# A change to a kernel

A Trainium2 kernel in raw Bass. Each change is traced through the code before it is run; then its result is given, and at the end why.

## The inputs

From the reference program:

~~~python
D_MODEL = 2048
BATCH = 1
SEQ = 256
DEPTH = 1
RET_HEADS = 4
RET_QK_DIM = 64
RET_V_DIM = 128
RET_WIDTH = RET_HEADS * RET_V_DIM
RET_CHUNK = 128
RET_COLS = 2 * RET_HEADS * RET_QK_DIM + 2 * RET_WIDTH
RWKV_HEADS = 8
RWKV_HEAD_DIM = 64
RWKV_WIDTH = RWKV_HEADS * RWKV_HEAD_DIM
RWKV_DECAY_RANK = 96
RWKV_A_RANK = 96
RWKV_GATE_RANK = 256
RWKV_GN_EPS = 64e-5
RWKV_COLS = 3 * RWKV_WIDTH + RWKV_DECAY_RANK + RWKV_A_RANK + RWKV_GATE_RANK
MOBA_HEADS = 8
MOBA_HEAD_DIM = 128
MOBA_WIDTH = MOBA_HEADS * MOBA_HEAD_DIM
MOBA_BLOCK = 256
MOBA_TOPK = 3
MOBA_Q_CHUNK = 32
MOBA_COLS = 3 * MOBA_WIDTH
NEG_INF = -1e30
MIX_WIDTH = RET_WIDTH + RWKV_WIDTH + MOBA_WIDTH
IN_COLS = RET_COLS + RWKV_COLS + MOBA_COLS
D_FF = 5632
CONV_WIDTH = 3
NORM_EPS = 1e-6
D_MIX = D_MODEL
D_FOURIER = D_MIX // 2
N_FOURIER_GROUPS = 4
FOURIER_GROUP = D_FOURIER // N_FOURIER_GROUPS
D_MLSTM = D_MIX - D_FOURIER
N_MLSTM_HEADS = 4
HEAD_V = D_MLSTM // N_MLSTM_HEADS
HEAD_QK = HEAD_V // 2
def setup_inputs(seed=0):
    out = dict(first_inputs(seed))
    for name, value in second_inputs(seed + 1).items():
        if name != "x":
            out[name + "_2"] = value
    return out
def setup_inputs(seed=0):
    import zlib
    import numpy as np
    out = dict(_drawn_inputs(seed))
    spreads = {}
    factors = {'rwkv_w_up': 8.0,
     'rwkv_a0': 8.0,
     'rwkv_k_k': 8.0,
     'rwkv_k_a': 8.0,
     'rwkv_ln_w': 8.0,
     'rwkv_ln_b': 8.0,
     'ffn_conv_b': 8.0,
     'norm_mix': 3.687,
     'norm_ffn': 3.528,
     'norm1_w_2': 8.0,
     'mlstm_norm_w_2': 28.191,
     'norm2_w_2': 8.0,
     'b_conv_2': 8.0,
     'norm_f_w_2': 7.708}
    for name, (base, spread) in spreads.items():
        noise = np.random.default_rng([zlib.crc32(name.encode()), seed]).standard_normal(out[name].shape)
        drawn = base * np.exp(spread * noise) if base else spread * noise
        out[name] = __import__('jax').numpy.asarray(drawn.astype(out[name].dtype))
    for name, factor in factors.items():
        out[name] = (out[name] * factor).astype(out[name].dtype)
    return out
~~~

## The kernel

This version passes the check below. Parts that the changes do not touch are left out, as marked.

~~~python
from contextlib import ExitStack, contextmanager
import numpy as np
import concourse.bass as bass
from concourse import mybir
F32 = mybir.dt.float32
F32R = mybir.dt.float32r
ALU = mybir.AluOpType
ACT = mybir.ActivationFunctionType
AX_X = mybir.AxisListType.X
P = 128
S = 256
D = 2048
KT = D // P
DFF = 5632
NFF = DFF // 512
SLAB = 1024
RING = 4
# ... lines 18 to 26 left out
DOWN_HALF = NFF * 4
B2 = B1_DOWN + 2 * DOWN_HALF
# ... lines 29 to 40 left out
NCOLS = _at
# ... lines 42 to 49 left out
N_KEPT = TABS["id64"][0] + TABS["id64"][1]
# ... lines 51 to 64 left out
    at = {}
# ... lines 66 to 71 left out
def rows_made(u):
# ... lines 73 to 77 left out
    at = {}
    for u, spot in zip(range(*units), spots):
# ... lines 80 to 91 left out
def tables():
    t = np.zeros((P, NTABS), np.float32)
    def put(name, a):
        at, n = TABS[name]
        t[:, at:at + n] = np.asarray(a, np.float64).reshape(P, n)
    i = np.arange(P)
    row, col = i[:, None], i[None, :]
# ... lines 99 to 125 left out
        self.n, self.i, self.per, self.last = {}, None, {}, None
    def up(self, sem):
        self.n[sem] = self.n.get(sem, 0) + 1
        v = self.n[sem]
        self.last = (sem, v if self.i is None else v + self.per.get(sem, 0) * self.i)
        return sem, 1
    @contextmanager
    def loop(self, eng, count, per):
        before = dict(self.n)
# ... lines 135 to 137 left out
        for sem in set(self.n) | set(per):
# ... lines 139 to 141 left out
        self.i, self.per, self.last = None, {}, None
class Semaphores:
    def __init__(self, nc, ctx):
        def new(name):
            return ctx.enter_context(nc.semaphore(name))
# ... lines 147 to 149 left out
        self.step = new("step")
# ... lines 151 to 176 left out
        self.f_abs = new("f_abs")
# ... lines 178 to 187 left out
        self.gates = new("gates")
# ... lines 189 to 194 left out
        self.gt_ready = new("gt_ready")
# ... lines 196 to 253 left out
        self.rows_made = new("rows_made")
# ... lines 255 to 264 left out
        self.slab_used = new("slab_used")
# ... lines 266 to 271 left out
        self.turned = new("turned")
        self.turned_out = new("turned_out")
        self.tx = new("tx")
        self.u_done = new("u_done")
        self.u_out = new("u_out")
        self.u_ready = new("u_ready")
        self.val_tap = new("val_tap")
# ... lines 279 to 284 stand in the diff
        self.y_full = new("y_full")
        self.y_gated = new("y_gated")
        self.y_out = new("y_out")
        self.y_ready = new("y_ready")
        self.yc = new("yc")
        self.yc_sq = new("yc_sq")
def build(nc, wstream, adastream, x_in, cols_in, conv_in, tabs_in, rw_in, wg_in, out):
    ctx = ExitStack()
    with ctx:
        sem = Semaphores(nc, ctx)
# ... lines 295 to 298 left out
        def sb(name, shape, dt=F32, offset=None):
            size = (int(np.prod(shape[1:])) * 4 + 31) // 32 * 32
            if offset is None:
                offset = base + used[0]
                used[0] += size
                assert used[0] <= total - 64, (name, used[0], total)
            t = nc.alloc_sbuf_tensor_at(name, shape, dt, offset=offset)
            return t, offset
        raw, _ = sb("raw", [P, RING, SLAB])
        whi, _ = sb("whi", [P, RING, SLAB], F32R)
        wlo, _ = sb("wlo", [P, RING, SLAB], F32R)
        hi_h, _ = sb("hi_h", [P, KT * S + 128], F32R)
        lo_h, _ = sb("lo_h", [P, KT * S + 128], F32R)
        hhi, mhi = (hi_h[:, a:a + KT * S].rearrange("p (k s) -> p k s", s=S) for a in (0, 32))
        hlo, mlo = (lo_h[:, a:a + KT * S].rearrange("p (k s) -> p k s", s=S) for a in (0, 32))
        gshi, gs_at = sb("gshi", [P, 2, 4, S], F32R)
        gslo, _ = sb("gslo", [P, 2, 4, S], F32R)
        ada_raw, _ = sb("ada_raw", [P, 2, 2048])
        acc, _ = sb("acc", [P, 2, 2, 256])
        cols, _ = sb("cols", [P, NCOLS])
        conv, _ = sb("conv", [P, 2, NFF, 32])
        modc, _ = sb("modc", [P, 192])
        cact, _ = sb("cact", [P, 32])
        tabs, _ = sb("tabs", [P, N_KEPT])
        colA, _ = sb("colA", [P, 16])
        mu1, _ = sb("mu1", [P, 20])
        cw, _ = sb("cw", [P, 32])
        small, _ = sb("small", [P, 256])
        rstd, _ = sb("rstd", [P, S])
        stat, _ = sb("stat", [P, 8])
# ... lines 329 to 335 stand in the diff
        bank = [psum[:, b, :] for b in range(8)]
        def tab(name):
            a, n = TABS[name]
            return tabs[:, a:a + n]
        def col(name, i, n=1):
            return cols[:, COLS[name] + i:COLS[name] + i + n]
        ident, ones, blk64 = tab("ident"), tab("ones"), tab("blk64")
        def page(i):
            if i < 15:
                return arena[:, i, :]
            if i < 19:
                return xT[:, 4 * (i - 15):4 * (i - 14), :].rearrange("p a s -> p (a s)")
            return gsf[:, i - 19, :]
# ... lines 349 to 354 left out
        def start_place(k, s):
            if k == 0:
                return ada_raw[:, s, :]
            return arena[:, 4 * k - 4 + 2 * s:4 * k - 2 + 2 * s, :].rearrange("p a n -> p (a n)")
# ... lines 359 to 380 left out
        scores = arena[:, 11:13, :].rearrange("p a n -> p (a n)")[:, 0:1536].rearrange("p (h n) -> p h n", n=384)
# ... lines 382 to 384 left out
        MOBA = [(7, 8, 9, 14), (10, 1, 5, 2)]
        MIXED1 = [13, 15, 14, 2]
        def rows(h):
            return slice(64 * h, 64 * h + 64)
        def pe_mix1(pe, st, mm, part, spot):
            def group(g, k0=0, k1=GS, kks=(0, 1)):
                assert st["slabs"] == g * GS + k0, (st["slabs"], g, k0)
                st["slabs"] = g * GS + k1 if kks[-1] == 1 else g * GS + k0
                part(g * GS, pair_of(g), k0, k1, "tok" if g in (G_TV, G_MV0, G_MV1) else None, None, kks)
# ... lines 394 to 396 left out
            def fill(n):
                for _ in range(n):
# ... lines 399 to 405 left out
            spot()
# ... lines 407 to 601 left out
            def moba_scores(n):
                q, k, _, _ = MOBA[n]
# ... lines 604 to 652 left out
        def act_mix1(act, copy, fn, his):
# ... lines 654 to 695 left out
            for n in range(8):
# ... lines 697 to 701 left out
                copy(halves(7 + n // 2)[:, n % 2, :], bank[(6, 4, 5)[n % 3]]).then_inc(sem.turned_out, 1)
            ahead = [G_TV * GS + 3]
# ... lines 704 to 706 left out
            for t in range(4):
# ... lines 708 to 711 left out
                for l in range(1, 6):
                    act.wait_ge(sem.u_done, 5 * t + l)
                    copy(UM, bank[4].rearrange("p (m t) -> p m t", t=P)).then_inc(sem.u_out, 1)
                    upto(f + 2 + l)
                act.wait_ge(sem.tx, t + 1)
                copy(WZ, bank[4].rearrange("p (m t) -> p m t", t=P), scale=-1.0).then_inc(sem.wz, 1)
                upto(f + 8)
                act.wait_ge(sem.qy, t + 1)
                copy(tiles(15)[:, t, :], bank[5][:, S:2 * S]).then_inc(sem.y_out, 1)
# ... lines 721 to 751 left out
            def moba_turned(n, h):
                act.wait_ge(sem.mo_turned, 4 * n + h + 1)
                copy(scores[:, h, :], bank[(6, 4, 5, 6)[h]][:, 0:384]).then_inc(sem.mo_pt, 1)
            def moba_out(n):
                act.wait_ge(sem.mo_values, n + 1)
                copy(page(MOBA[n][3]), flat(2)).then_inc(sem.mo_out, 1)
            def mixed_hi(k):
                act.wait_ge(*((sem.ret_out, 1), (sem.rw_out, 1), (sem.mo_out, 1), (sem.mo_out, 2))[k])
                copy(mhi[:, 4 * k:4 * k + 4, :], tiles(MIXED1[k])).then_inc(sem.mix_hi, 1)
# ... lines 761 to 782 left out
        def dve_mix1(dve, at, st, tt, ts, stt, unit_rows):
            V = nc.vector
            ts(mu1[:, 0:16], col("mu", 0, 16), -1.0, 1.0, ALU.mult, ALU.add).then_inc(*at.up(sem.step))
            ts(mu1[:, 16:20], col("k_a", 0, 4), -1.0, 1.0, ALU.mult, ALU.add).then_inc(*at.up(sem.mu1_ready))
            for e, g in enumerate(LEAVING):
# ... lines 788 to 790 left out
                for j in range(4):
                    c = 4 * g + j
                    t = tiles(g)[:, j, :]
                    stt(t[:, 1:S], pair(pair_of(g))[:, j, 0:S - 1], col("mu", c), t[:, 1:S], ALU.mult, ALU.add).then_inc(*at.up(sem.rw_mixed if j == 3 else sem.step))
            unit_rows()
            V.memset(page(12), 1.0).then_inc(*at.up(sem.step))
            one = at.last
            for j in range(4):
                ts(tiles(10)[:, j, :], tiles(1)[:, j, :], col("k_k", j), None, ALU.mult).then_inc(*at.up(sem.kk0 if j == 3 else sem.step))
            dve.wait_ge(*one)
            V.memset(page(12).rearrange("p (c s) -> p c s", s=64)[:, :, 0:1], 0.0).then_inc(*at.up(sem.step))
            dve.wait_ge(sem.lora_out, 1)
            ts(page(4), page(4), -EXP_HALF, None, ALU.mult).then_inc(*at.up(sem.step))
            dve.wait_ge(*at.last)
            V.tensor_tensor_scan(page(7), page(12), page(4), 0.0, ALU.mult, ALU.add).then_inc(*at.up(sem.cl))
            dve.wait_ge(*at.last)
            tt(page(4), page(7), page(4), ALU.subtract).then_inc(*at.up(sem.clx))
            unit_rows()
            dve.wait_ge(sem.lora_out, 2)
            for j in range(4):
                ts(tiles(12)[:, j, :], tiles(5)[:, j, :], col("k_a", j), mu1[:, 16 + j:17 + j], ALU.mult, ALU.add).then_inc(*at.up(sem.step))
# ... lines 812 to 816 left out
            for j in range(4):
                ts(tiles(13)[:, j, :], tiles(13)[:, j, :], col("r_k", j), None, ALU.mult).then_inc(*at.up(sem.rk_ready if j == 3 else sem.step))
            dve.wait_ge(sem.kk_sum, 1)
            ts(page(11), flat(2), 1e-24, None, ALU.max).then_inc(*at.up(sem.kk_ms))
# ... lines 821 to 825 left out
            V.reciprocal(page(11), page(11)).then_inc(*at.up(sem.step))
# ... lines 827 to 844 left out
            for t in range(4):
# ... lines 846 to 855 left out
                V.tensor_copy(XM[:, :, 64:128], bank[5][:, 0:S].rearrange("p (m v) -> p m v", v=64)).then_inc(*at.up(sem.step))
# ... lines 857 to 860 left out
                tt(TT, eye, MT, ALU.subtract).then_inc(*at.up(sem.step))
                dve.wait_ge(sem.mt_turned, t + 1)
                tt(TM, eye, bank[6].rearrange("p (m t) -> p m t", t=P), ALU.subtract).then_inc(*at.up(sem.t_ready))
                dve.wait_ge(*at.last)
                tt(MT, L1T, level(1), ALU.mult).then_inc(*at.up(sem.mt))
                for l in range(1, 6):
# ... lines 867 to 872 left out
                    if l < 5:
                        tt(TM, TM, bank[5].rearrange("p (m t) -> p m t", t=P), ALU.subtract).then_inc(*at.up(sem.step))
                    tt(TT, TT, bank[6].rearrange("p (m t) -> p m t", t=P), ALU.subtract).then_inc(*at.up(sem.t_ready))
# ... lines 876 to 878 left out
                for cc in range(2):
                    tt(FT[:, t, cc::2, :], bank[(6, 4)[cc]][:, 0:P].rearrange("p (b j) -> p b j", j=64),
                       tab("id64").unsqueeze(1).broadcast_to([P, 2, 64]), ALU.add).then_inc(*at.up(sem.f_out if cc else sem.step))
            pcv = pc[:].rearrange("p (t c) -> p t c", c=4)
            def decayed(c, src):
                tt(mstate[:, c % 2, :, :], src, pcv[:, :, c:c + 1].broadcast_to([P, 4, 64]), ALU.mult).then_inc(*at.up(sem.m_ready))
# ... lines 885 to 902 left out
            stt(page(15), flat(2), -1.0 / 64, page(15), ALU.mult, ALU.add).then_inc(*at.up(sem.yc))
            dve.wait_ge(sem.gn_var, 1)
            ts(page(4), flat(2), 1.0 / 64, 64e-5, ALU.mult, ALU.add).then_inc(*at.up(sem.gn_ms))
# ... lines 906 to 912 left out
            V.reciprocal(page(4), page(4)).then_inc(*at.up(sem.step))
# ... lines 914 to 916 left out
            ts(page(0), flat(2), 1.0 / P, EPS, ALU.mult, ALU.add).then_inc(*at.up(sem.ret_ms))
            def moba_bias(n):
                for h in range(4):
# ... lines 920 to 922 left out
                    stt(mscores[:, h, 0:P], alibi[:, P:S], slope, o[:, 0:P], ALU.mult, ALU.add).then_inc(*at.up(sem.step))
                    stt(mscores[:, h, P:P + S], alibi, slope, o[:, P:P + S], ALU.mult, ALU.add).then_inc(*at.up(sem.mo_biased))
                dve.wait_ge(*at.last)
                V.tensor_reduce(small[:, 0:4], mscores[:, :, 0:P], AX_X, ALU.max).then_inc(*at.up(sem.step))
                V.tensor_reduce(small[:, 4:8], mscores[:, :, P:P + S], AX_X, ALU.max).then_inc(*at.up(sem.step))
                dve.wait_ge(*at.last)
                ts(small[:, 0:8], small[:, 0:8], -1.0, None, ALU.mult).then_inc(*at.up(sem.mo_max))
            def moba_norm(n):
                dve.wait_ge(sem.mo_exp, n + 1)
                V.reciprocal(small[:, 8:16], small[:, 8:16]).then_inc(*at.up(sem.step))
                dve.wait_ge(*at.last)
                for h in range(4):
                    for ib in range(2):
                        s = mscores[:, h, P * ib:P + S * ib]
                        c = 8 + 4 * ib + h
                        ts(s, s, small[:, c:c + 1], None, ALU.mult).then_inc(*at.up(sem.mo_p if h == 3 and ib else sem.step))
# ... lines 939 to 942 left out
            for j in range(4):
                y = tiles(15)[:, j, :]
                ts(y, y, col("ln_w", j), col("ln_b", j), ALU.mult, ALU.add).then_inc(*at.up(sem.step))
# ... lines 946 to 952 left out
            V.reciprocal(page(0), page(0)).then_inc(*at.up(sem.step))
# ... lines 954 to 963 left out
            for k, pg in enumerate(MIXED1):
                dve.wait_ge(sem.mix_hi, k + 1)
                tt(mlo[:, 4 * k:4 * k + 4, :], tiles(pg), mhi[:, 4 * k:4 * k + 4, :].bitcast(F32),
                   ALU.subtract).then_inc(*at.up(sem.mix_split))
                if k == 0:
                    unit_rows()
        MQ, MK, MV, MU, MG, MY, MF = 0, 1, (2, 3), (4, 5), (6, 7), (8, 9), (10, 11)
        ORDER2 = ("q", "k", "v0", "u0", "v1", "u1", "g0", "g1")
        KEPT2 = {"q": MQ, "k": MK, "v0": MV[0], "v1": MV[1], "u0": MU[0], "u1": MU[1], "g0": MG[0], "g1": MG[1]}
# ... lines 973 to 984 stand in the diff
        pf0, pf1 = page(21)[:, 0:256], page(21)[:, 256:384]
        pb0, pb1 = page(21)[:, 384:512], page(21)[:, 512:768]
        PARTS = ((pf0, 0, slice(0, S), 0), (pf1, 1, slice(P, S), 0), (pb1, 1, slice(0, S), 1), (pb0, 0, slice(0, P), 1))
        inv = page(22)[:, 0:512]
# ... lines 989 to 995 stand in the diff
                if s == 3:
                    st["free"][g % 2] = (sem.kept, 10 + g)
                st["slabs"] = GS * g + 2 * s + 2
                if st["slabs"] in SPOTS2:
                    spot()
            halves_done = [3 * 2 * GS]
            def advance(n):
                for _ in range(n):
                    g, k = divmod(halves_done[0], 2 * GS)
                    part(B2 + g * GS, g % 2, k // 2, k // 2 + 1, "tok" if ORDER2[g][0] in "vu" else None, None, (k % 2,))
                    halves_done[0] += 1
                    st["slabs"] = halves_done[0] // 2
                    if k == 2 * GS - 1:
                        st["free"][g % 2] = (sem.kept, 10 + g)
                        spot()
            def head_scores(h):
# ... lines 1012 to 1020 left out
                for bk, row in ((5, row_m), (6, row_s)):
                    for d in range(2):
                        r = 32 * d + h
                        ins = mm(bank[bk][:, d * S:(d + 1) * S], ident[BOTH, r:r + 1].broadcast_to([64, P]), row[BOTH, :],
# ... lines 1025 to 1033 left out
            def head_values(h):
# ... lines 1035 to 1037 left out
                for t in range(2):
                    ch = slice((h % 2) * S + t * P, (h % 2) * S + (t + 1) * P)
# ... lines 1040 to 1049 left out
            def fourier_tokens(n):
# ... lines 1051 to 1055 left out
                for dt in range(2):
                    for tb in range(2):
                        c = (n % 2) * S + dt * P
                        ins = mm(bank[(4, 5)[dt]], halves(MU[n // 2])[:, tb, c:c + P], dft[:, tb, :], tb == 0, tb == 1)
                        if tb:
# ... lines 1061 to 1064 left out
                for o in range(2):
                    for dt in range(2):
                        for cs in range(2):
                            ins = mm(bank[6][:, o * S:(o + 1) * S], dft[:, dt, cs * S + o * P:cs * S + (o + 1) * P],
                               a[:, dt, cs * S:(cs + 1) * S], o == 0 and dt == 0 and cs == 0, dt == 1 and cs == 1)
                            if o and dt and cs:
                                ins.then_inc(sem.dft_done, 1)
# ... lines 1072 to 1096 stand in the diff
            pe.wait_ge(sem.rows_out, 1)
            for tb in range(2):
                ins = mm(bank[5][:, tb * 64:(tb + 1) * 64], row_c[BOTH, tb * P:(tb + 1) * P], ident[BOTH, 0:64],
                   tb == 0, True)
                if tb:
                    ins.then_inc(sem.ccol, 1)
# ... lines 1103 to 1139 left out
            spot()
        def act_mix2(act, copy, fn, his):
            def kept(name):
                g = ORDER2.index(name)
                act.wait_ge(sem.slab_used, B2 + (g + 1) * GS)
                f, scale = (ACT.Sigmoid, 1.0) if name[0] == "g" else (ACT.Copy, P ** -0.5 if name == "q" else 1.0)
                nc.scalar.activation(page(KEPT2[name]), flat(g % 2), f, scale=scale).then_inc(sem.kept, 1)
            def ahead(g, s, n=2):
                n0 = B2 + g * GS + 2 * s + 3
                his(n0, n0 + n)
# ... lines 1150 to 1164 left out
            def fourier_a(n):
                for dt in range(2):
                    act.wait_ge(sem.dft_done, 3 * n + dt + 1)
                    a = halves(12)[:, dt, :]
                    copy(a[:, 0:S], bank[4 + dt][:, 0:S])
                    copy(a[:, S:2 * S], bank[4 + dt][:, S:2 * S], scale=-1.0).then_inc(sem.dft_out, 1)
# ... lines 1171 to 1179 stand in the diff
            act.wait_ge(sem.f_abs, 1)
            fn(f_abs, f_abs, ACT.Exp).then_inc(sem.f_exp, 1)
            act.wait_ge(sem.f_exp, 1)
            fn(f_abs, f_abs, ACT.Ln, bias=1.0).then_inc(sem.f_ln, 1)
            for s in range(1, 4):
                ahead(1, s)
            kept("k")
            for s in range(4):
                ahead(2, s)
            kept("v0")
            def upto(f):
                his(0, B2 + 3 * GS + f // 2 + 4)
# ... lines 1192 to 1222 left out
            kept("g1")
            def mixed_hi(k):
                act.wait_ge(*((sem.dft_out, 6 * k + 6) if k < 2 else (sem.y_gated, k - 1)))
                copy(mhi[:, 4 * k:4 * k + 4, :], tiles(MIXED2[k])).then_inc(sem.mix_hi, 1)
            mixed_hi(0)
            fourier_y(3)
            for k in range(1, 4):
# ... lines 1230 to 1258 stand in the diff
            tt(row_c[FWD], gi[FWD], row_b[FWD], ALU.subtract).then_inc(*at.up(sem.step))
            dve.wait_ge(*at.last)
            tt(row_c[BWD], gi[BWD], row_b[BWD], ALU.add).then_inc(*at.up(sem.rows_out))
            dve.wait_ge(*at.last)
            V.tensor_tensor_scan(row_m[FWD], zero, row_c[FWD], -3e38, ALU.add, ALU.max).then_inc(*at.up(sem.step))
            V.tensor_copy(row_m[BWD], row_c[BWD]).then_inc(*at.up(sem.step))
# ... lines 1265 to 1269 left out
            stt(row_s[FWD], row_b[FWD], -1.0, row_m[FWD], ALU.mult, ALU.subtract).then_inc(*at.up(sem.step))
            tt(row_s[BWD], row_b[BWD], row_m[BWD], ALU.subtract).then_inc(*at.up(sem.step))
            dve.wait_ge(*at.last)
            ts(row_m[BOTH], row_m[BOTH], -1.0, None, ALU.mult).then_inc(*at.up(sem.rows_out))
            dve.wait_ge(sem.ccol, 1)
            V.tensor_copy(ccol.rearrange("p b (d x) -> p b d x", d=2),
# ... lines 1276 to 1280 left out
            def head(h, s):
                if s == 0:
# ... lines 1283 to 1285 left out
                    V.tensor_copy(pf0[:, P:S], m[:, P:S]).then_inc(*at.up(sem.step))
# ... lines 1287 to 1292 left out
                if s == 1:
                    dve.wait_ge(sem.den_made, h + 1)
                    dve.wait_ge(sem.floor_made, h + 1)
                    stt(inv, bank[5], -1.0, floor_, ALU.mult, ALU.max).then_inc(*at.up(sem.step))
# ... lines 1297 to 1299 left out
                    V.reciprocal(inv, inv).then_inc(*at.up(sem.step))
# ... lines 1301 to 1306 left out
                if s == 3:
                    dve.wait_ge(sem.hsum, h + 1)
                    ts(hrms, bank[5][:, 0:S], 1.0 / S, EPS, ALU.mult, ALU.add).then_inc(*at.up(sem.hms))
                    dve.wait_ge(sem.hsd, h + 1)
                    V.reciprocal(hrms, hrms).then_inc(*at.up(sem.step))
                    dve.wait_ge(*at.last)
                    for t in range(2):
                        stt(tiles(MY[h // 2])[:, 2 * (h % 2) + t, :], bank[4][:, t * S:(t + 1) * S],
                            col("mlstm_norm", 2 * h + t), hrms, ALU.mult, ALU.mult).then_inc(*at.up(sem.m_out if t else sem.step))
            def mixed_lo(k):
                dve.wait_ge(sem.mix_hi, 4 + k + 1)
                tt(mlo[:, 4 * k:4 * k + 4, :], tiles(MIXED2[k]), mhi[:, 4 * k:4 * k + 4, :].bitcast(F32),
                   ALU.subtract).then_inc(*at.up(sem.mix_split))
# ... lines 1320 to 1340 left out
        def _(sp):
# ... lines 1342 to 1353 left out
            def ada(s, per=0, i=0):
                u = st["unit"]
                m = 2 * u + s + 2 * per * i
                if s and by_pe(u - 1):
                    sp.wait_ge(sem.ada_rows, rows_made(u - 1))
# ... lines 1359 to 1440 left out
            sp.wait_ge(sem.slab_used, B2)
# ... lines 1442 to 1445 left out
            sp.dma_start(small[:], wg_in).then_inc(sem.tables2_landed, 16)
# ... lines 1447 to 1457 left out
        def _(pool):
            def stretch(n0, n1, step):
                with pool.Fori(0, (n1 - n0) // RING) as i:
                    for q in range(0, RING, step):
                        pool.wait_ge(sem.hi_ready, n0 + q + 1 + RING * i)
                        nc.gpsimd.tensor_tensor(wlo[:, q, :], raw[:, q, :], whi[:, q, :].bitcast(F32),
                                                     ALU.subtract).then_inc(sem.lo_ready, 1)
# ... lines 1465 to 1467 left out
        def _(act):
            def copy(out_, in_, scale=1.0):
                return nc.scalar.activation(out_, in_, ACT.Copy, scale=scale)
            def fn(out_, in_, f, **kw):
                return nc.scalar.activation(out_, in_, f, **kw)
            def hi(n, per=0, i=0):
# ... lines 1474 to 1477 left out
                if n >= RING:
                    act.wait_ge(sem.slab_used, n - RING + 1 + per * i)
                copy(whi[:, q, :], raw[:, q, :]).then_inc(sem.hi_ready, 1)
# ... lines 1481 to 1518 left out
            def gs_hi(n0, b, kk):
                kc = kk % NFF
                act.wait_ge(sem.g_made, NFF * b + (kk % NFF + 1 if kk < NFF else NFF))
                if kk >= 2:
                    act.wait_ge(sem.slab_used, n0 + 4 * (kk - 1))
                copy(gshi[:, kk % 2, :, :], gT[:, 4 * kc:4 * kc + 4, :]).then_inc(sem.gs_hi, 1)
# ... lines 1525 to 1603 left out
            for i in range(GS):
                act.wait_ge(sem.u_ready, i + 1)
                copy(hhi[:, 2 * i:2 * i + 2, :], start_u(i)).then_inc(sem.h_hi, 1)
# ... lines 1607 to 1618 left out
        def _(pe):
            st = {"free": {0: None, 1: None}, "finished": 0}
            def mm(o, lhsT, rhs, start, stop=True):
                return nc.tensor.matmul(o, lhsT, rhs, start=start, stop=stop, skip_group_check=True)
            def product(o, lh, ll, rh, rl, start, stop):
                mm(o, lh, rh, start, False)
                mm(o, ll, rh, False, False)
                return mm(o, lh, rl, False, stop)
# ... lines 1627 to 1629 left out
            def slab(n, p, rh, rl, first, last, per=0, i=0, kks=(0, 1)):
                ready(n, per, i)
                q = n % RING
                for kk in kks:
                    for j in range(4):
# ... lines 1635 to 1637 left out
                        if kk == 1 and j == 3:
                            ins.then_inc(sem.slab_used, 1)
            def slab_tok(n, p, k, first, last, kks=(0, 1)):
                ready(n)
                q = n % RING
                for kk in kks:
                    w = slice(kk * 512, (kk + 1) * 512)
                    for tb in range(2):
# ... lines 1646 to 1650 left out
                        if kk == 1 and tb == 1:
                            ins.then_inc(sem.slab_used, 1)
            def slab_down(n, p, rh, rl, first, last, per=0, i=0, final=False):
# ... lines 1654 to 1656 left out
                for kk, tb in sorted(steps, key=lambda s: s[1]) if final else steps:
# ... lines 1658 to 1663 left out
                    if kk == 1 and tb == 1:
                        ins.then_inc(sem.slab_used, 1)
# ... lines 1666 to 1682 left out
            def ada_half(u, s, place, rows):
                for k in range(8):
                    kt = 8 * s + k
# ... lines 1686 to 1690 left out
            def spot():
# ... lines 1692 to 1703 left out
            def part(n0, p, k0, k1, form=None, h_at=None, kks=(0, 1), h=(hhi, hlo)):
# ... lines 1705 to 1754 left out
            def up(n0, b, h0, segments):
                done = 0
                gb = NFF * b
                def body(t, i, per, units):
                    for half in range(2):
                        p = 1 - half
                        free = (sem.free_val, sem.free_gate)[half]
                        if i is None and t == 0:
                            pe.wait_ge(*st["free"][p])
                        else:
                            pe.wait_ge(free, gb + t + (0 if i is None else i))
                        for k in range(GS):
                            if units == 1 and half == 1 and k == 2:
                                finish(0, per, 0 if i is None else i)
                            if i is None and t == 0 and half == 0:
                                pe.wait_ge(sem.h_ready, h0 + k + 1)
                            slab(n0 + 2 * GS * t + half * GS + k, p, mhi[:, 2 * k:2 * k + 2, :],
                                 mlo[:, 2 * k:2 * k + 2, :], k == 0, k == GS - 1, 2 * GS * per, 0 if i is None else i)
                        if units == 2:
                            finish(0, units * per, 0 if i is None else i)
                for turns, units in segments:
                    if done == 0:
                        body(0, None, 0, units)
                        done, turns = 1, turns - 1
                    before = st["finished"]
                    with pe.Fori(0, turns) as i:
                        body(done, i, 1, units)
                    st["finished"] = before + units * turns
                    done += turns
            def down(n0, b, N, x0, units):
# ... lines 1785 to 1797 left out
                def turn(pg, p, tbs=(0, 1)):
                    for tb in tbs:
                        for j in range(4):
                            ins = nc.tensor.transpose(pair(p)[:, j, tb * P:(tb + 1) * P],
                                                      halves(pg)[:, tb, j * P:(j + 1) * P], ident)
                            if tb and j == 3:
# ... lines 1804 to 1840 left out
                for tb in range(2):
                    pe.wait_ge(sem.down_out, 5 * b + 4 + tb)
                    turn(12, 2, (tb,))
# ... lines 1844 to 1862 left out
            for n, (g, i) in enumerate(TOGETHER):
# ... lines 1864 to 1869 left out
                    start_sums(i + 1)
                slab(n, pair_of(g), hhi[:, 2 * i:2 * i + 2, :], hlo[:, 2 * i:2 * i + 2, :], i == 0, i == GS - 1)
            st.update(unit=MIX_UNITS1[0], units=MIX_UNITS1, spots=SPOTS1, slabs=3 * GS, after_taken={MIX_UNITS1[0]: 8})
            pe_mix1(pe, st, mm, part, spot)
            output(B1_OUT, MIX1, 1, 0, (sem.mix_split, 0, 2))
            up(B1_UP, 0, 8, [(NFF, 2)])
# ... lines 1876 to 1882 stand in the diff
        @block.vector
        def _(dve):
            at = Count()
            V = nc.vector
            st = {"unit": 0}
            def tt(o, a, b, op_):
                return V.tensor_tensor(o, a, b, op_)
            def ts(o, a, s1, s2, op0, op1=ALU.bypass):
                if s2 is None:
                    return V.tensor_scalar(o, a, s1, None, op0)
                return V.tensor_scalar(o, a, s1, s2, op0, op1)
            def stt(o, a, s, b, op0, op1):
                return V.scalar_tensor_tensor(out=o, in0=a, scalar=s, in1=b, op0=op0, op1=op1)
            def modulation(u, static=True, per=0, i=0):
                dve.wait_ge(sem.ada_sum, u + 1 + per * i)
                s = bass.ds(2 * u + 2 * per * i, 2) if per else slice(2 * u, 2 * u + 2)
                b = bass.ds(COLS["bada"] + 2 * u + 2 * per * i, 2) if per else \
                    slice(COLS["bada"] + 2 * u, COLS["bada"] + 2 * u + 2)
                tt(modc[:, s], ffn_sums, cols[:, b], ALU.add).then_inc(*at.up(sem.step))
            def rows(u, b=0):
                dve.wait_ge(sem.ada_rows, rows_made(u))
                if u > 1:
                    dve.wait_ge(sem.ada_sum, u - (u < START_UNITS))
                V.tensor_copy(acc[:, b, 0, :], bank[6 + u % 2 if u < START_UNITS else 7][:, 0:256]
                              ).then_inc(*at.up(sem.acc_ready))
            def taken(u0, u1):
                tt(modc[:, 2 * u0:2 * u1], bank[7][:, sums_at + 2 * u0:sums_at + 2 * u1],
                   col("bada", 2 * u0, 2 * (u1 - u0)), ALU.add).then_inc(*at.up(sem.sums_taken))
            def sums_of(i):
                return bank[7][:, i * 256:(i + 1) * 256]
            def products(kts, src, base, c0, used_at=None):
                marks = st["marks"]
                for kt in kts:
                    w = src[:, (kt - base) * 256:(kt - base + 1) * 256]
                    o = sums_of(kt % 2)
                    c = cact[:, c0 + kt:c0 + kt + 1]
                    signal = sem.ada_used if kt == used_at else sem.step
                    if kt < 2:
                        dve.wait_ge(*marks[kt])
                        ts(o, w, c, None, ALU.mult).then_inc(*at.up(signal))
                    else:
                        dve.wait_ge(*marks[kt % 2])
                        stt(acc[:, 0, 1, :] if kt == KT - 1 else o, w, c, o, ALU.mult, ALU.add).then_inc(*at.up(signal))
                    marks[kt % 2] = at.last
# ... lines 1927 to 1947 left out
            def unit_rows():
                u = st["spot"]
                st["spot"] += 1
                if u > st["unit"]:
                    rows(u - 1)
            def norm0():
                dve.wait_ge(sem.sq_used, 4)
                ts(rstd[:], bank[0][:, 0:S], 1.0 / D, EPS, ALU.mult, ALU.add).then_inc(*at.up(sem.ms_ready))
                dve.wait_ge(sem.sd_ready, 1)
                V.reciprocal(rstd[:], rstd[:]).then_inc(*at.up(sem.step))
                dve.wait_ge(*at.last)
            def norm(N):
                n = 2 if N == 2 else 1
                dve.wait_ge(sem.sq_used, 4 * (NORMS[N] + 1))
                V.tensor_copy(ms_part[:, 0:n * S], bank[6][:, 0:n * S]).then_inc(*at.up(sem.norm_dve))
                dve.wait_ge(sem.norm_pe, 2 * NORMS[N] - 1)
                if N == 2:
                    ts(stat[:, 2:4], bank[6][:, 0:2], 1.0 / D, EPS, ALU.mult, ALU.add).then_inc(*at.up(sem.step))
                    dve.wait_ge(*at.last)
                    ts(stat[:, 4:6], stat[:, 2:4], EPS, None, ALU.mult).then_inc(*at.up(sem.step))
                    dve.wait_ge(*at.last)
                    stt(stat[:, 0:2], bank[6][:, 2:4], 1.0 / D, stat[:, 4:6], ALU.mult, ALU.add).then_inc(*at.up(sem.ms_ready))
                else:
                    ts(stat[:, 0:2], bank[6][:, 0:2], 1.0 / D, EPS, ALU.mult, ALU.add).then_inc(*at.up(sem.ms_ready))
                dve.wait_ge(sem.sd_ready, NORMS[N] + 1)
                V.reciprocal(stat[:, 0:2 * n], stat[:, 0:2 * n]).then_inc(*at.up(sem.norm_dve))
                dve.wait_ge(sem.norm_pe, 2 * NORMS[N])
            def modulated(N, h0, gain, u0, up_at=None):
                shift, scale = u0, u0 + 16
                stt(colA[:], modc[:, scale:scale + 16], 1.0, col(gain, 0, 16), ALU.add, ALU.mult).then_inc(*at.up(sem.step))
                if N == 2:
                    dve.wait_ge(*at.last)
                    tt(colA[:], colA[:], col("norm_final", 0, 16), ALU.mult).then_inc(*at.up(sem.step))
# ... lines 1981 to 1985 left out
                def low(i):
                    dve.wait_ge(sem.h_hi, h0 + i + 1)
                    for j in range(2):
                        c = 2 * i + j
                        stt(lo_[:, c, :], norm_u(i)[:, j, :], modc[:, shift + c:shift + c + 1],
                            hi_[:, c, :].bitcast(F32), ALU.add, ALU.subtract).then_inc(*at.up(sem.h_ready if j else sem.step))
# ... lines 1992 to 2016 left out
            def lo2(n, per=0, i=0):
# ... lines 2018 to 2021 left out
                tt(wlo[:, q, :], raw[:, q, :], whi[:, q, :].bitcast(F32), ALU.subtract).then_inc(*at.up(sem.lo2_ready))
# ... lines 2023 to 2028 left out
            def gs_lo(b, kk, per=0, i=0):
# ... lines 2030 to 2032 left out
                tt(gslo[:, kk % 2, :, :], src, gshi[:, kk % 2, :, :].bitcast(F32), ALU.subtract).then_inc(*at.up(sem.gs_lo))
            def ffn(n0, b, segments):
                done = 0
                for turns, units, own in segments:
                    u0 = st["unit"]
                    first, last = done == 0, done == NFF - 1
                    with at.loop(dve, turns, {sem.lo2_ready: GS - first, sem.gs_lo: 2 * last, sem.cw_ready: 1, sem.free_val: 1, sem.free_gate: 1,
# ... lines 2040 to 2042 left out
                        for half in range(2):
# ... lines 2044 to 2079 left out
                            for j in range(4):
# ... lines 2081 to 2083 left out
                                stt(t[:, j, o], u[:, j, f], cw[:, c + 2:c + 3], t[:, j, o], ALU.mult, ALU.add).then_inc(*at.up((sem.free_val, sem.free_gate)[half] if j == 3 else sem.step))
# ... lines 2085 to 2133 left out
            tt(gain2[:], col("norm_final", 0, 16), col("norm_final", 0, 16), ALU.mult).then_inc(*at.up(sem.step))
            V.memset(bank[6][:, 0:256], 0.0).then_inc(*at.up(sem.step))
            V.memset(bank[7], 0.0).then_inc(*at.up(sem.psum_zero))
# ... lines 2137 to 2139 left out
            for i in range(GS):
# ... lines 2141 to 2147 left out
                tt(u, xT[:, two, :], rstd[:].unsqueeze(1).broadcast_to([P, 2, S]), ALU.mult).then_inc(*at.up(sem.step))
# ... lines 2149 to 2154 left out
                stt(colA[:, two], modc[:, scale], 1.0, col("norm_mix", 2 * i, 2), ALU.add, ALU.mult).then_inc(*at.up(sem.step))
# ... lines 2156 to 2269 left out
~~~

## The check

Each version is built for the chip and then run in the instruction-level simulator with its race detector on. The run must end, and the outputs must be finite and agree with the reference within bounds. A version can fail by a data race, a semaphore race, a deadlock, NaN or inf, wrong values, a read of memory that it has not written, or a refusal by the build. The simulator fills memory that was never written with NaN and refuses most reads of bytes that still belong to an earlier tile. The race detector takes semaphore waits and drains, with what follows from them, as order. Queue order serves between TensorE's matmuls and transposes, except in the row-tile case below; on another engine it does not order a compute instruction's write after an earlier compute instruction's read, whatever the distance. It also counts as data races, when nothing orders them, two engines on one PSUM bank and 32-partition quadrant, reads included; two matmuls from different row tiles of one tiling mode into one bank and quadrant; and two Pool instructions in which different Q7 cores both read or both write the same 16 partitions, the cores being counted from each operand's start partition. A wait on an engine's compute instruction covers its earlier compute instructions. Most reads of SBUF or PSUM bytes last written under another tensor's name are refused, padding included.

## Change 1, to the kernel above

~~~diff
--- before.py
+++ after.py
@@ -279,6 +279,7 @@
         self.wg_hi = new("wg_hi")
         self.wg_ready = new("wg_ready")
         self.wz = new("wz")
+        self.wz0 = new("wz0")
         self.x_landed = new("x_landed")
         self.x_made = new("x_made")
         self.x_ready = new("x_ready")
@@ -329,7 +330,8 @@
         gain2, _ = sb("gain2", [P, 16])
         pc, _ = sb("pc", [P, 16])
         xT, _ = sb("xT", [P, KT, S])
-        arena, _ = sb("arena", [P, 15, 1024])
+        arena, arena_at = sb("arena", [P, 15, 1024])
+        wgs, _ = sb("wgs", [P, 2, KT, P], F32R, offset=arena_at + 4 * 4096)
         gT = arena[:, 0:11, :].rearrange("p a (b s) -> p (a b) s", s=S)
         gsf, _ = sb("gs_pages", [P, 4, 1024], F32, offset=gs_at)
         psum = ctx.enter_context(nc.psum_tensor("psum", [P, 8, 512], F32))
@@ -973,12 +975,15 @@
         MIXED2 = (MF[0], MF[1], MY[0], MY[1])
         def kept2(name):
             return 9 + ORDER2.index(name) + 1
-        wg_hi, wg_lo = gslo[:, 0, 0, :], gslo[:, 0, 1, :]
+        def gate_columns(part):
+            return wgs[:, part].rearrange("p k (g r) -> p k g r", r=32)[:, :, :, 0:4]
+        wg_in4 = small[:].rearrange("p (k g h) -> p k g h", g=4, h=4)
         dft = halves(19)
-        gate_tok = page(22)[:, 0:256].rearrange("p (k b c) -> p k b c", k=2, b=2)
-        gate_in = page(22)[:, 512:544].rearrange("p (b c) -> p b c", c=16)
-        f_min = page(22)[:, 544:560].rearrange("p (b c) -> p b c", c=8)
-        f_abs = page(22)[:, 560:576].rearrange("p (b c) -> p b c", c=8)
+        gate_bias = stat[:, 6:7]
+        gate_one = page(22)[:, 768:784]
+        FORGET = slice(64, 128)
+        gate_in = page(22)[:, 0:256]
+        f_min, f_abs = page(22)[FORGET, 256:512], page(22)[FORGET, 512:768]
         row_c, row_m, row_b, row_s = (tiles(14)[:, k, :] for k in range(4))
         FWD, BWD, BOTH = slice(0, 32), slice(32, 64), slice(0, 64)
         ccol = pc[:].rearrange("p (b r) -> p b r", r=8)
@@ -989,7 +994,7 @@
         floor_ = page(22)[:, 512:1024]
         hsq, hrms = page(13)[:, 0:512], page(13)[:, 512:768]
         mask_f, mask_b = page(20)[:, S:2 * S], page(20)[:, 0:S]
-        def pe_mix2(pe, st, mm, part, spot):
+        def pe_mix2(pe, st, mm, product, part, spot):
             def slot(g, s):
                 part(B2 + g * GS, g % 2, 2 * s, 2 * s + 2, "tok" if ORDER2[g][0] in "vu" else None,
                      (sem.h_ready, 16, 1) if g == 0 else None)
@@ -1072,25 +1077,14 @@
             for s in range(4):
                 slot(0, s)
             pe.wait_ge(sem.wg_ready, 1)
-            for tb in range(2):
-                o = bank[5][:, tb * 16:(tb + 1) * 16]
-                t = slice(tb * P, (tb + 1) * P)
-                for kt in range(KT):
-                    w = slice(kt * 16, kt * 16 + 16)
-                    mm(o, hhi[:, kt, t], wg_hi[:, w], tb == 0 and kt == 0, False)
-                    mm(o, hlo[:, kt, t], wg_hi[:, w], False, False)
-                    ins = mm(o, hhi[:, kt, t], wg_lo[:, w], False, kt == KT - 1)
-                    if tb and kt == KT - 1:
-                        ins.then_inc(sem.gates, 1)
+            for kt in range(KT):
+                ins = product(bank[5][:, 0:S], wgs[:, 0, kt, :], wgs[:, 1, kt, :], hhi[:, kt, :], hlo[:, kt, :],
+                              kt == 0, kt == KT - 1)
+            ins.then_inc(sem.gates, 1)
             slot(1, 0)
             slot(1, 1)
             pe.wait_ge(sem.gt_ready, 1)
-            for k in range(2):
-                for tb in range(2):
-                    ins = mm(bank[4][BOTH, k * S + tb * P:k * S + (tb + 1) * P], gate_tok[:, k, tb, :], ident,
-                       k == 0 and tb == 0, True)
-                    if k and tb:
-                        ins.then_inc(sem.rows_made, 1)
+            mm(bank[4][BOTH, 0:S], ident[FORGET, FORGET], f_min, True).then_inc(sem.rows_made, 1)
             slot(1, 2)
             slot(1, 3)
             slot(2, 0)
@@ -1171,9 +1165,11 @@
             def fourier_y(n):
                 act.wait_ge(sem.dft_done, 3 * n + 3)
                 copy(halves(MF[n // 2])[:, n % 2, :], bank[6]).then_inc(sem.dft_out, 1)
+            ahead(0, 0)
             act.wait_ge(sem.tables2_landed, 48)
-            copy(wg_hi, small[:]).then_inc(sem.wg_hi, 1)
-            for s in range(4):
+            act.wait_ge(sem.wz0, 1)
+            copy(gate_columns(0), wg_in4).then_inc(sem.wg_hi, 1)
+            for s in range(1, 4):
                 ahead(0, s)
             kept("q")
             ahead(1, 0)
@@ -1230,29 +1226,31 @@
                 mixed_hi(k)
         def dve_mix2(dve, at, st, tt, ts, stt, unit_rows, scaled):
             V = nc.vector
-            dve.wait_ge(sem.wg_hi, 1)
-            tt(wg_lo, small[:], wg_hi.bitcast(F32), ALU.subtract).then_inc(*at.up(sem.wg_ready))
-            V.memset(page(22)[:, 0:256], 0.0).then_inc(*at.up(sem.step))
             V.memset(page(21)[:, 512:768], 1.0).then_inc(*at.up(sem.step))
             V.memset(page(21)[:, 768:1024], 0.0).then_inc(*at.up(sem.step))
+            dve.wait_ge(sem.slab_used, B2)
+            V.memset(arena[:, 4:8, :], 0.0).then_inc(*at.up(sem.wz0))
+            zeroed = at.last
+            tt(gate_one.rearrange("p (g h) -> p g h", h=4), ident.rearrange("p (g r) -> p g r", r=32)[:, :, 0:4],
+               col("bgates", 0, 16).rearrange("p (g h) -> p g h", h=4), ALU.mult).then_inc(*at.up(sem.step))
+            dve.wait_ge(*at.last)
+            V.tensor_reduce(gate_bias, gate_one, AX_X, ALU.add).then_inc(*at.up(sem.step))
+            dve.wait_ge(*zeroed)
+            dve.wait_ge(sem.wg_hi, 1)
+            tt(gate_columns(1), wg_in4, gate_columns(0).bitcast(F32), ALU.subtract).then_inc(*at.up(sem.wg_ready))
             unit_rows()
             one, zero = page(21)[BOTH, 512:768], page(21)[FWD, 768:1024]
             dve.wait_ge(sem.gates, 1)
-            tt(gate_in, bank[5][:, 0:32].rearrange("p (b c) -> p b c", c=16),
-               col("bgates", 0, 16).unsqueeze(1).broadcast_to([P, 2, 16]), ALU.add).then_inc(*at.up(sem.step))
-            dve.wait_ge(*at.last)
-            ts(f_min, gate_in[:, :, 8:16], 0.0, None, ALU.min).then_inc(*at.up(sem.step))
-            V.tensor_copy(gate_tok[:, 0].rearrange("p b (d x) -> p b d x", d=2)[:, :, :, 0:4],
-                               gate_in[:, :, 0:8].rearrange("p b (d x) -> p b d x", d=2)).then_inc(*at.up(sem.step))
-            dve.wait_ge(*at.last)
-            stt(f_abs, f_min, 2.0, gate_in[:, :, 8:16], ALU.mult, ALU.subtract).then_inc(*at.up(sem.f_abs))
+            ts(gate_in, bank[5][:, 0:S], gate_bias, None, ALU.add).then_inc(*at.up(sem.step))
+            dve.wait_ge(*at.last)
+            ts(f_min, gate_in[FORGET], 0.0, None, ALU.min).then_inc(*at.up(sem.step))
+            dve.wait_ge(*at.last)
+            stt(f_abs, f_min, 2.0, gate_in[FORGET], ALU.mult, ALU.subtract).then_inc(*at.up(sem.f_abs))
             dve.wait_ge(sem.f_ln, 1)
-            tt(gate_tok[:, 1].rearrange("p b (d x) -> p b d x", d=2)[:, :, :, 0:4],
-               f_min.rearrange("p b (d x) -> p b d x", d=2), f_abs.rearrange("p b (d x) -> p b d x", d=2),
-               ALU.subtract).then_inc(*at.up(sem.gt_ready))
+            tt(f_min, f_min, f_abs, ALU.subtract).then_inc(*at.up(sem.gt_ready))
             unit_rows()
             dve.wait_ge(sem.rows_made, 1)
-            gi, gf = bank[4][:, 0:S], bank[4][:, S:2 * S]
+            gi, gf = gate_in, bank[4][:, 0:S]
             V.tensor_tensor_scan(row_b[BOTH], one, gf[BOTH], 0.0, ALU.mult, ALU.add).then_inc(*at.up(sem.step))
             dve.wait_ge(*at.last)
             tt(row_b[BWD], row_b[BWD], gf[BWD], ALU.subtract).then_inc(*at.up(sem.step))
@@ -1876,7 +1874,7 @@
             down(B1_DOWN, 0, 2, 4, True)
             st["free"] = {0: (sem.x_ready, 8), 1: (sem.x_ready, 8)}
             st.update(unit=MIX_UNITS2[0], units=MIX_UNITS2, spots=SPOTS2, slabs=0, after_taken={MIX_UNITS2[0]: 10})
-            pe_mix2(pe, st, mm, part, spot)
+            pe_mix2(pe, st, mm, product, part, spot)
             output(B2_OUT, MIX2, 4, 12, (sem.mix_split, 4, 2))
             up(B2_UP, 1, 24, [(8, 1), (3, 0)])
             down(B2_DOWN, 1, 5, 16, False)
~~~

### Trace

1. The diff, hunk by hunk.
- `Semaphores` gains `wz0`.
- `arena` now returns its offset, and `wgs` [P, 2, KT, P] F32R is placed at `arena_at + 4 * 4096`.
- `wg_hi`/`wg_lo` in `gslo` go. `gate_columns(part)`, `wg_in4`, `gate_bias`, `gate_one`, `FORGET` and new views `gate_in`, `f_min`, `f_abs` in page 22 arrive.
- `pe_mix2` takes `product`. The gate matmuls become one 128-row by 256-column product in bank 5.
- The transposing matmuls become one matmul of `f_min` into bank 4.
- ACT runs `ahead(0, 0)` first, waits on `wz0`, then copies `gate_columns(0)`.
- DVE memsets `arena[:, 4:8, :]`, makes the bias column, splits the low part and computes gates by row. `gi` is now `gate_in`.
- The call passes `product`.

2. Geometry of `wgs`. One `arena` page is 1024 fp32, so 4096 bytes per partition. `wgs` has 2 * 16 * 128 * 4 = 16384 bytes, exactly pages 4 to 7. `wgs[:, 0]` is pages 4 and 5, `wgs[:, 1]` pages 6 and 7. The offset argument adds nothing to `used[0]`, so space is unchanged.

3. Could pages 4 to 7 still be in use when the memset starts? In block 1 they hold part of `gT` (pages 0 to 10). DVE runs `dve.wait_ge(sem.slab_used, B2)` first. Those pages feed `gshi` and `gslo`, which feed the slabs of the down product; the slab count B2 means these matmuls completed, hence the splits read before them. Later, `kept("u0")` writes page 4 after `slab_used` reaches B2 + 4 * GS, and PE issues the gate product after group 0, so that wait covers it. Ordering is closed on both sides.

4. Is the handshake live? DVE: memset raises `wz0`. ACT waits `wz0` 1 and `tables2_landed` 48, then raises `wg_hi`. DVE waits `wg_hi` 1, writes `gate_columns(1)` and raises `wg_ready`. PE waits `wg_ready` after four slots of group 0. ACT has called `ahead(0, 0)` before waiting; DVE needs only block 1's slabs. SP loads `small` after `sp.wait_ge(sem.slab_used, B2)`, which does not need the gates. No cycle appears in the printed lines. `wz0` has one increment and one target value.

5. Bias column. `ident` viewed as (g 4, r 32) with r in 0:4 gives 16 entries; for partition 32g + h only entry (g, h) is 1. Multiplying by `col("bgates", 0, 16)` and adding over X leaves bias 4g + h in partition 32g + h. `stat` has 8 columns and the visible norms use 0 to 5. The reduce waits on `at.last` of the multiply. Rows without a gate get 0. Values close.

6. Weight layout. `small` has 256 columns, k 16 by g 4 by h 4. `gate_columns(part)` is [P, 16, 4, 4], matching `wg_in4`. Product output row 32g + h is gate 4g + h: input forward at 0, input backward at 32, forget at 64 and 96. `gi[FWD]`, `gi[BWD]` and `FORGET` agree.

7. Forget path. `f_min` and `gate_in[FORGET]` both start at partition 64, same quadrant. f_abs = 2 min(x,0) - x = -|x|; Exp then Ln with bias 1 gives log(1 + e^-|x|); `f_min - f_abs` is log sigmoid. PE: `ident[FORGET, FORGET]` is a 64 by 64 identity, K = 64 at row 64, output partitions 0 to 63. Input and output start partitions are allowed by the Trainium skill's tile positions. `mm(..., True)` sets start, stop defaults to True. Legal. The subtract in place reads and writes the same elements.

8. Who writes each byte of `wgs` before PE reads it? PE reads `wgs[:, 0, kt, :]` and `wgs[:, 1, kt, :]`, all 128 columns for each kt. Writes under the name `wgs`: ACT `copy(gate_columns(0), wg_in4)` and DVE `tt(gate_columns(1), ...)`. `gate_columns` takes `[:, :, :, 0:4]` of r = 32, so for kt = 0 columns 0-3, 32-35, 64-67 and 96-99 only. The same holds for kt = 7 and kt = 15.

9. That is 16 of 128 columns per kt and part. The other 112 come from `V.memset(arena[:, 4:8, :], 0.0)`, a write through the tensor `arena`. Is there any other write under `wgs`? The diff is the only place that makes the name, and it holds just the two copies above. So columns 4 to 31, for example, were last written under `arena`.

10. Does the check tolerate this? It states that most reads of bytes last written under another tensor's name are refused, padding included. `wgs` is its own tensor, from its own `alloc_sbuf_tensor_at` call, unlike `gT`, which is a view of `arena`. The zeros are right in value, and ordered through `wz0`, `wg_hi` and `wg_ready`, but the name differs. The first `product` at kt = 0 loads `wgs[:, 0, 0, :]` as the stationary operand and reads column 4. The refusal falls there, on every schedule.

11. Contrast with the existing overlay: `hhi` and `mhi` are two views of the single tensor `hi_h`, 32 elements apart, so a shifted read stays under one name. `gs_pages` overlays `gshi` and `gslo` under its own name, and the changed code writes `gate_in`, `f_min`, `f_abs` and `gate_one` in page 22 through that name before reading them. Page 22 therefore closes; `wgs` does not.

12. Remaining: bank 5 columns 0 to 255 are read by DVE after `gates` 1, which the last product raises. The `slab_used` wait precedes the memset, but the two page 21 memsets before it write the region that was `gslo`; their position as DVE's first work matches a region last read by block 1's product, and the wait that formerly stood ahead of them, `sem.wg_hi`, went. Is there a race? The lines ending `dve_mix2`'s predecessor are left out: a block 2 norm there depends on the finished down product, whose values DVE needs for `h_ready`. `norm(N)` waits `sq_used` for the last of PE's sums, which comes after all down outputs, so block 1's matmuls are done. This closes as far as the printed lines show.

13. Weighing: values, order and shapes hold. The certain fault is the read of the zero columns of `wgs`, last written as `arena`. The forecast is a refused read at the first gate matmul, before any output.

Verdict before the run: it reads memory that it has not written, or goes out of bounds (chance of passing: 8 in 100).

### Result

The version read memory that it had not written, or went out of bounds.

~~~text
RuntimeError: Attempt to read data for sbuf tensor wgs_73 (id: 30) accessed memory that's potentially conflicting with
  - arena_72 (line 306, 
~~~

## Trying a fix

Steps 9 and 10 found this: `wgs_73` is what the gate product reads, and `arena_72` is the name that last wrote its 112 zero columns per `kt` and part. The message is cut after `line 306`. The zeros must be written through `wgs`, before `gate_columns(0)`.

~~~diff
--- before.py
+++ after.py
@@ -1227,8 +1227,10 @@
         def dve_mix2(dve, at, st, tt, ts, stt, unit_rows, scaled):
             V = nc.vector
+            dve.wait_ge(sem.slab_used, B2)
             V.memset(page(21)[:, 512:768], 1.0).then_inc(*at.up(sem.step))
             V.memset(page(21)[:, 768:1024], 0.0).then_inc(*at.up(sem.step))
-            dve.wait_ge(sem.slab_used, B2)
-            V.memset(arena[:, 4:8, :], 0.0).then_inc(*at.up(sem.wz0))
+            dve.wait_ge(*at.last)
+            V.tensor_copy(wgs[:].rearrange("p a k c -> p (a k) c"),
+                          page(21)[:, 768:896].unsqueeze(1).broadcast_to([P, 32, P])).then_inc(*at.up(sem.wz0))
             zeroed = at.last
             tt(gate_one.rearrange("p (g h) -> p g h", h=4), ident.rearrange("p (g r) -> p g r", r=32)[:, :, 0:4],
~~~

The copy fills all 2 * 16 * 128 elements under `wgs` in its own F32R type, from zeros that the new wait shows are written. That wait also covers earlier DVE accesses of pages 4 to 7, and `slab_used` now precedes the page 21 memsets. `wz0` still rises once, and no space is added. The risks are the broadcast source, and a left-out reader of these pages or a fault in the later gate path, which the refusal hid. Chance of passing: 80 in 100.

The patched version passed the check.

The run confirms the naming fault; the patched version was not run on a chip. The same zeros reach the same bytes, so the patch only quiets the check. It gives up the page 21 memsets ahead of `slab_used`, and the clearing now waits for those memsets. This pass does not show whether that moved wait was needed. The printed lines show no other place with this slip.

## Why change 1 failed

The deciding rule is the check's own: most reads of bytes last written under another tensor's name are refused, padding included. Before the change the gate weights did not break it. They were `wg_hi` and `wg_lo`, two 256-column views of `gslo`, each written whole under that name before PE read it.

By the code the zeros were already right and ordered through `wz0`, `wg_hi` and `wg_ready`, so only the checker objects.

The trace in hindsight. Steps 8 to 10 decided it. Step 2's 16384 bytes and step 9's count hold on recount.

The patched version keeps the bias and layout of steps 5 and 6 and the forget path of step 7, so the simulator accepts them there. It keeps the handshake of step 4 as well, with a broadcast copy in place of the memset that raised `wz0`.

It puts the `slab_used` wait ahead of the page 21 memsets, so its pass does not settle step 12's doubt about the order that the change had. Step 12 rested on left-out lines for what precedes `dve_mix2`, and step 3 leaned on left-out lines for the last readers of pages 4 to 7.

To carry over. When a change lays a new tensor over an older one and fills only some columns, check that every byte read through the new tensor, padding included, was last written under its name, since this check refuses even correct values written under the old one.
